# A change to a kernel

A Trainium2 kernel in Tile. Each change is traced through the code before it is run; then its result is given, and at the end why.

## The inputs

From the reference program:

~~~python
D_MODEL = 2048
BATCH = 1
SEQ = 256
DEPTH = 1
SB_HEADS = 8
SB_HEAD_DIM = 128
SB_WIDTH = SB_HEADS * SB_HEAD_DIM
Q_BLOCK = 128
S5_WIDTH = 1024
S5_GROUP = 16
S5_GROUPS = S5_WIDTH // S5_GROUP
S5_STATE = 64
ML_HEADS = 4
ML_HEAD_DIM = 256
ML_WIDTH = ML_HEADS * ML_HEAD_DIM
ML_CHUNK = 64
ML_CONV = 4
N_GROUPS = 4
EXPERTS_PER_GROUP = 8
N_EXPERTS = N_GROUPS * EXPERTS_PER_GROUP
TOP_K = 2
EXPERT_FF = 256
EPS = 1e-6
IN_SIZES = (SB_WIDTH, SB_WIDTH, SB_WIDTH,
            S5_WIDTH,
            ML_WIDTH, ML_WIDTH, ML_WIDTH, ML_WIDTH,
            ML_HEADS, ML_HEADS,
            D_MODEL, D_MODEL, D_MODEL)
IN_COLS = sum(IN_SIZES)
kernel_name = "hybrid_sb_s5_mlstm_hmoe_adaln"
~~~

The reference program's inputs, by name, type and shape:

~~~text
x: float32 [1, 256, 2048]
c: float32 [1, 2048]
norm_mix_g: float32 [1, 2048]
norm_moe_g: float32 [1, 2048]
final_g: float32 [2048]
w_ada: float32 [1, 2048, 12288]
b_ada: float32 [1, 12288]
w_in: float32 [1, 2048, 14344]
ml_conv: float32 [1, 4, 2048]
ml_i_bias: float32 [1, 4]
ml_f_bias: float32 [1, 4]
s5_lam_re: float32 [1, 64, 64]
s5_lam_im: float32 [1, 64, 64]
s5_log_dt: float32 [1, 64]
s5_b_re: float32 [1, 64, 64, 16]
s5_b_im: float32 [1, 64, 64, 16]
s5_c_re: float32 [1, 64, 16, 64]
s5_c_im: float32 [1, 64, 16, 64]
s5_d: float32 [1, 1024]
s5_w_glu: float32 [1, 1024, 1024]
p_sb: float32 [1, 1024, 2048]
p_s5: float32 [1, 1024, 2048]
p_ml: float32 [1, 1024, 2048]
w_out: float32 [1, 2048, 2048]
moe_w_group: float32 [1, 2048, 4]
moe_b_group: float32 [1, 4]
moe_w_router: float32 [1, 2048, 32]
moe_b_router: float32 [1, 32]
moe_w1: float32 [1, 32, 2048, 256]
moe_w3: float32 [1, 32, 2048, 256]
moe_w2: float32 [1, 32, 256, 2048]
~~~

## The kernel

This version passes the check below. Parts that the changes do not touch are left out, as marked.

~~~python
import math
from contextlib import ExitStack
import numpy as np
import concourse.bass as bass
import concourse.tile as tile
from concourse import mybir
from concourse._compat import with_exitstack
F32 = mybir.dt.float32
F32R = mybir.dt.float32r
I32 = mybir.dt.int32
AF = mybir.ActivationFunctionType
ALU = mybir.AluOpType
AX = mybir.AxisListType
PSUM = bass.MemoryType.PSUM
P = 128
D = 2048
T = 256
W = 1024
NE = 32
FF = 256
# ... lines 21 to 36 left out
def kernel_body(ctx: ExitStack, tc: tile.TileContext, A, out, dbg=None):
# ... lines 38 to 43 left out
    ps = pool("ps", bufs=4, space=PSUM)
    def psum(tag, name):
        return ps.tile([P, 512], F32, tag=tag, name=name)
# ... lines 47 to 73 left out
    hT = [cp.tile([P, 16, T], F32R, tag=f"H{i}", name=f"hT{i}") for i in range(2)]
    def load_raw(src_ap, shape, name, rp=None, bufs=None):
        raw = (rp or st).tile([P, 2048], F32, tag="raw", bufs=bufs, name=name)
# ... lines 77 to 86 left out
    def split(src, shape, name):
        hi = st.tile([P, 1024], F32R, tag="hi", name=name + "h")
        lo = st.tile([P, 1024], F32R, tag="lo", name=name + "l")
        names = "abc"[:len(shape)]
        kw = {names[i]: shape[i] for i in range(len(shape))}
        hv, lv = hi, lo
        if len(shape) > 1:
            pat = f"p ({' '.join(names)}) -> p {' '.join(names)}"
            hv, lv = hi.rearrange(pat, **kw), lo.rearrange(pat, **kw)
        nc.scalar.copy(out=hv, in_=src)
        nc.vector.tensor_tensor(out=lv, in0=src, in1=hv.bitcast(F32), op=ALU.subtract)
        return hv, lv
    def wsplit(src_ap, name):
        raw = load_raw(src_ap, (4, 512), name)
        parts = [split(raw[:, 2 * h:2 * h + 2, :], (2, 512), f"{name}_{h}") for h in range(2)]
        return lambda kk: (parts[kk // 2][0][:, kk % 2], parts[kk // 2][1][:, kk % 2])
    def mm3(o, lhs, rhs, start, stop, **kw):
        nc.tensor.matmul(o, lhsT=lhs[0], rhs=rhs[0], start=start, stop=False, **kw)
        nc.tensor.matmul(o, lhsT=lhs[0], rhs=rhs[1], start=False, stop=False, **kw)
        nc.tensor.matmul(o, lhsT=lhs[1], rhs=rhs[0], start=False, stop=stop, **kw)
# ... lines 107 to 110 left out
    class ChanChunk:
        def __init__(self, name, src, nk, mov, tag, evac):
            self.name, self.src, self.nj, self.mov, self.tag, self.evac = name, src, nk // 4, mov, tag, evac
        def step(self, j):
# ... lines 115 to 118 left out
            for kk in range(4):
                wh, wl = w(kk)
# ... lines 121 to 133 left out
    class TokChunk:
        def __init__(self, name, src, nk, mov, tag, evac):
            self.name, self.src, self.nj, self.mov, self.tag, self.evac = name, src, nk // 4, mov, tag, evac
        def run(self):
            b = [psum(self.tag, f"{self.name}_b{i}") for i in range(2)]
            for j in range(self.nj):
                w = wsplit(self.src(j), f"{self.name}_w{j}")
                for kk in range(4):
                    wh, wl = w(kk)
# ... lines 143 to 154 left out
    def transpose(o, i, n):
        nc.tensor.transpose(o, i, ident[:n, :n])
    def scoped(name, **kw):
        es = ExitStack()
        return es, es.enter_context(tc.tile_pool(name=name, bufs=1, reuse_waits="tile", **kw))
# ... lines 160 to 163 left out
    modc = cp.tile([P, 6, 16], F32, name="modc")
    G1 = cp.tile([P, 16], F32, name="G1")
    def ada_cols(v, acc, ncols, kcols):
        pt = psum("ms", f"adac{v}_{kcols}")
        n = ncols // 128
        for q in range(n):
            blk, kk = divmod(q, 4)
# ... lines 171 to 174 left out
    def ada_first(v, j):
        acc = pbp.tile([P, 1024], F32, tag="acc", bufs=1, name=f"acc{v}_{j}")
        a = acc[:, :512]
        for jr in range(4):
            raw = load_raw(A["w_ada"][512 * jr:512 * jr + 512, v * D + 512 * j:v * D + 512 * j + 512]
# ... lines 180 to 187 left out
    def ada_rest():
        for v in (2, 3, 4, 5):
            for half in range(2):
                acc = pbp.tile([P, 1024], F32, tag="acc", bufs=1, name=f"accr{v}_{half}")
                for jr in range(4):
                    for kp in range(2):
                        c0 = v * D + 1024 * half
                        raw = load_raw(A["w_ada"][512 * jr:512 * jr + 512, c0:c0 + 1024]
# ... lines 196 to 211 left out
        for tt in range(2):
            junk = st.tile([P, D], F32, tag="raw", name=f"junk{tt}")
            nc.scalar.activation(junk, x_sb[:, tt, :], AF.Square, accum_out=ss[:, tt:tt + 1])
        nc.scalar.activation(rstd, ss, AF.Sqrt, bias=eps_t, scale=1.0 / D)
        nc.vector.reciprocal(rstd, rstd)
        for tt in range(2):
            nc.vector.tensor_scalar(x_sb[:, tt, :], x_sb[:, tt, :], rstd[:, tt:tt + 1], None, op0=ALU.mult)
    def hT_block(j):
        sl = slice(4 * j, 4 * j + 4)
# ... lines 221 to 223 left out
        for kp in range(2):
            pt = psum("ms", f"xT{j}_{kp}").rearrange("p (k t) -> p k t", k=2)
            for q in range(2):
                kk = 2 * kp + q
# ... lines 228 to 230 left out
            for q in range(2):
                kk = 2 * kp + q
                k = 4 * j + kk
                nc.scalar.activation(h[:, kk, :], pt[:, q, :], AF.Identity, bias=modc[:, 0, k:k + 1],
                                     scale=G1[:, k:k + 1])
        nc.scalar.copy(out=hT[0][:, sl, :], in_=h)
# ... lines 237 to 239 left out
    def s5_params():
# ... lines 241 to 254 left out
        V = nc.vector
        xr, xi = t32(), t32()
        V.tensor_tensor(out=v2(xr), in0=v2(lre), in1=dtb, op=ALU.mult)
        V.tensor_tensor(out=v2(xi), in0=v2(lim), in1=dtb, op=ALU.mult)
# ... lines 259 to 276 left out
        V.tensor_tensor(out=cm1, in0=sh, in1=sh, op=ALU.mult)
# ... lines 278 to 284 left out
        V.tensor_tensor(out=em, in0=em, in1=xc, op=ALU.mult)
        V.tensor_tensor(out=mk, in0=xc, in1=xr, op=ALU.is_equal)
        V.tensor_scalar(em2, er, 1.0, None, op0=ALU.subtract)
        V.tensor_tensor(out=em, in0=em, in1=em2, op=ALU.subtract)
        V.tensor_tensor(out=em, in0=em, in1=mk, op=ALU.mult)
        V.tensor_tensor(out=em, in0=em, in1=em2, op=ALU.add)
        nr, ni, lr = t32(), t32(), t32()
        V.tensor_tensor(out=nr, in0=em, in1=cm1, op=ALU.mult)
        V.tensor_tensor(out=nr, in0=nr, in1=em, op=ALU.add)
        V.tensor_tensor(out=nr, in0=nr, in1=cm1, op=ALU.add)
        V.tensor_tensor(out=ni, in0=er, in1=sn, op=ALU.mult)
        V.tensor_scalar(lr, cm1, 1.0, None, op0=ALU.add)
        V.tensor_tensor(out=lr, in0=lr, in1=er, op=ALU.mult)
        dn, t1, cr, ci = t32(), t32(), t32(), t32()
        V.tensor_tensor(out=dn, in0=lre, in1=lre, op=ALU.mult)
        V.tensor_tensor(out=t1, in0=lim, in1=lim, op=ALU.mult)
        V.tensor_tensor(out=dn, in0=dn, in1=t1, op=ALU.add)
        V.reciprocal(dn, dn)
        V.tensor_tensor(out=cr, in0=nr, in1=lre, op=ALU.mult)
        V.tensor_tensor(out=t1, in0=ni, in1=lim, op=ALU.mult)
        V.tensor_tensor(out=cr, in0=cr, in1=t1, op=ALU.add)
        V.tensor_tensor(out=cr, in0=cr, in1=dn, op=ALU.mult)
        V.tensor_tensor(out=ci, in0=ni, in1=lre, op=ALU.mult)
        V.tensor_tensor(out=t1, in0=nr, in1=lim, op=ALU.mult)
        V.tensor_tensor(out=ci, in0=ci, in1=t1, op=ALU.subtract)
        V.tensor_tensor(out=ci, in0=ci, in1=dn, op=ALU.mult)
        pt = psum("ms", "s5c")
# ... lines 312 to 319 left out
        V.tensor_copy(out=LI, in_=pt[:, 32:64])
        V.tensor_scalar(LIn, pt[:, 32:64], -1.0, None, op0=ALU.mult)
        V.tensor_copy(out=cf, in_=pt[:, 64:128].rearrange("p (r j) -> p r j", r=2))
# ... lines 323 to 352 left out
        for r, nm in enumerate(("s5_c_re", "s5_c_im")):
# ... lines 354 to 358 left out
            for u4 in range(2):
# ... lines 360 to 362 left out
                nc.scalar.copy(out=CT[:, 4 * u4:4 * u4 + 4, r, :], in_=pt)
# ... lines 364 to 367 left out
        pt = psum("ms", "stgT")
        transpose(pt[:, :72], stg, 72)
        tapd = cp.tile([P, 72], F32, name="tapd")
        V.tensor_copy(out=tapd, in_=pt[:, :72])
        s5["tap"] = tapd[:, :64].rearrange("p (w c) -> p w c", w=4)
        s5["d"] = tapd[:, 64:72]
    def ev_copy(dst, c0, scale=None):
        def f(i, b):
            o = dst[:, c0 + 2 * i:c0 + 2 * i + 2, :]
            if scale is None:
                nc.scalar.copy(out=o, in_=b)
            else:
                nc.scalar.activation(o, b, AF.Copy, scale=scale)
        return f
    def ev_conv(dst, c0, q0):
        def f(i, b):
            for m in range(2):
# ... lines 385 to 389 left out
                for s in range(1, 4):
                    nc.vector.scalar_tensor_tensor(o[:, s:], b[:, m, :T - s], tap[:, 3 - s, col:col + 1],
                                                   o[:, s:], op0=ALU.mult, op1=ALU.add)
            o2 = dst[:, 2 * i:2 * i + 2, :]
            nc.scalar.activation(o2, o2, AF.Silu)
        return f
    def ev_tok(dst):
        def f(tt, b):
            nc.scalar.copy(out=dst[:, tt, :], in_=b)
        return f
    TB = 128
    def s5_run():
# ... lines 402 to 405 left out
        V = nc.vector
        for tb in range(T // TB):
# ... lines 408 to 410 left out
            for r in range(2):
                for u4 in range(2):
                    bank = [psum("ms", f"bub{tb}_{r}_{u4}_{q}").rearrange("p (u t) -> p u t", u=4)
                            for q in range(4)]
                    for uu in range(4):
                        ut = 4 * u4 + uu
                        for q in range(4):
                            sl = slice(32 * q, 32 * q + 32)
                            nc.tensor.matmul(bank[q][:, uu, :], lhsT=BT[sl, ut, r, :],
                                             rhs=u_sb[sl, ut, t0:t0 + TB], start=True, stop=True)
                    for q in range(4):
                        nc.scalar.copy(out=buv[:, r, 4 * u4:4 * u4 + 4, q, :], in_=bank[q])
                    yield
            for t in range(TB):
                cur = bu[:, :, :, t]
# ... lines 426 to 434 left out
                V.tensor_tensor(out=pp, in0=pp, in1=qq, op=ALU.add)
                V.tensor_tensor(out=cur, in0=cur, in1=pp, op=ALU.add)
# ... lines 437 to 440 left out
            for u4 in range(2):
                pt = psum("ms", f"yc{tb}_{u4}").rearrange("p (u t) -> p u t", u=4)
                for uu in range(4):
                    ut = 4 * u4 + uu
                    for q in range(4):
                        sl = slice(32 * q, 32 * q + 32)
# ... lines 447 to 449 left out
                for uu in range(4):
                    ut = 4 * u4 + uu
                    o = u_sb[:, ut, t0:t0 + TB]
                    V.scalar_tensor_tensor(o, o, s5["d"][:, ut:ut + 1], pt[:, uu, :], op0=ALU.mult, op1=ALU.add)
# ... lines 454 to 457 left out
        nc.scalar.copy(out=ygs[0], in_=yg)
        V.tensor_tensor(out=ygs[1], in0=yg, in1=ygs[0].bitcast(F32), op=ALU.subtract)
        s5["ygs"] = ygs
        yield
    def glu_chunk(c4, ysp):
        def ev(i, b):
            sg = pbp.tile([P, 2, T], F32, tag="sgb", bufs=2, name=f"glu{c4}_{i}")
# ... lines 465 to 467 left out
            nc.scalar.copy(out=ysp[0][:, c:c + 2, :], in_=sg)
            nc.vector.tensor_tensor(out=ysp[1][:, c:c + 2, :], in0=sg, in1=ysp[0][:, c:c + 2, :].bitcast(F32),
                                    op=ALU.subtract)
        ChanChunk(f"glu{c4}", rows_kp(A["s5_w_glu"], 512 * c4), 8, s5["ygs"], "mm", ev).run()
    ml = {}
    p1 = None
    def gates_chunk():
# ... lines 475 to 479 left out
        wh = p1.tile([P, 16, 8], F32R, name="wifh")
        wl = p1.tile([P, 16, 8], F32R, name="wifl")
        nc.scalar.copy(out=wh, in_=wif)
        nc.vector.tensor_tensor(out=wl, in0=wif, in1=wh.bitcast(F32), op=ALU.subtract)
# ... lines 484 to 486 left out
        pt = psum("ms", "gif")
        for k in range(16):
            mm3(pt[:8, :T], (wh[:, k, :], wl[:, k, :]), (hT[0][:, k, :], hT[1][:, k, :]), k == 0, k == 15)
        g8 = p1.tile([8, T], F32, name="g8")
        nc.scalar.activation(g8, pt[:8, :T], AF.Identity, bias=bias8)
# ... lines 492 to 494 left out
        V = nc.vector
        e4 = p1.tile([4, T], F32, name="e4")
        nc.scalar.activation(e4, f4, AF.Abs)
        nc.scalar.activation(e4, e4, AF.Exp, scale=-1.0)
        nc.scalar.activation(e4, e4, AF.Ln, bias=ones[:4, 0:1])
        V.scalar_tensor_tensor(f4, f4, 0.0, e4, op0=ALU.min, op1=ALU.subtract)
        on4 = cp.tile([4, T], F32, name="on4")
        nc.gpsimd.memset(on4, 1.0)
        V.tensor_tensor_scan(e4, on4, f4, 0.0, op0=ALU.mult, op1=ALU.add)
        F4 = e4
        a4 = i4
        V.tensor_tensor(out=a4, in0=i4, in1=F4, op=ALU.subtract)
        M4 = p1.tile([4, T], F32, name="M4")
        V.tensor_tensor_scan(M4, on4, a4, 0.0, op0=ALU.mult, op1=ALU.max)
        em4 = F4
        V.tensor_tensor(out=em4, in0=F4, in1=M4, op=ALU.add)
        nc.scalar.activation(em4, em4, AF.Exp, scale=-1.0)
        pa = psum("ms", "aT")
# ... lines 513 to 515 left out
        V.tensor_copy(out=acol, in_=pa[:, :8].rearrange("p (s h) -> p s h", s=2))
        ml["M4"], ml["em4"], ml["acol"] = M4, em4, acol
    SEG = ((0, 0, 256), (256, 128, 256))
    def mlstm_den(den_ps, h, hh, S):
        for s in range(2):
            o, t0, t1 = SEG[s]
            nc.tensor.matmul(den_ps[:4, t0:t1], lhsT=colsel[:, h, :], rhs=S[:, o:o + t1 - t0],
                             start=(hh == 0 and s == 0), stop=(hh == 1 and s == 1), skip_group_check=True)
    def mlstm_scores(qt, kt, h, hh):
        V = nc.vector
        pm = psum("ms", f"Mb{h}")
        nc.tensor.matmul(pm[:, :T], lhsT=sel4[:, h, :], rhs=ml["M4"], start=True, stop=True)
        E = p1.tile([P, 384], F32, tag="E", bufs=2, name=f"mlE{h}")
        for s in range(2):
            o, t0, t1 = SEG[s]
            V.tensor_scalar(E[:, o:o + t1 - t0], pm[:, t0:t1], ml["acol"][:, s, h:h + 1], 0.0,
                            op0=ALU.subtract, op1=ALU.max)
        nc.scalar.activation(E, E, AF.Exp, scale=-1.0)
        for o in (0, 256):
            V.tensor_tensor(out=E[:, o:o + 128], in0=E[:, o:o + 128], in1=le, op=ALU.mult)
        pk = psum("ms", f"kq{h}")
        for s in range(2):
            o, t0, t1 = SEG[s]
            for d in range(2):
                nc.tensor.matmul(pk[:, o:o + t1 - t0], lhsT=kt[:, 2 * hh + d, 128 * s:128 * s + 128],
                                 rhs=qt[:, 2 * hh + d, t0:t1], start=(d == 0), stop=(d == 1))
        S = p1.tile([P, 384], F32, tag="mlS", bufs=2, name=f"mlS{h}")
        V.scalar_tensor_tensor(S, pk[:, :384], 256.0 ** -0.5, E, op0=ALU.mult, op1=ALU.mult)
        return S
    def mlstm_out(h, hh, S, v_sb, o_sb, rec4, yd):
        V = nc.vector
        pn = psum("ms", f"num{h}").rearrange("p (v t) -> p v t", v=2)
        for vt in range(2):
            c0 = 256 * hh + 128 * vt
# ... lines 550 to 553 left out
        pr = psum("ms", f"rb{h}")
        nc.tensor.matmul(pr[:, :T], lhsT=sel4[:, h, :], rhs=rec4, start=True, stop=True)
        y = p1.tile([P, 2, T], F32, tag="mly", name=f"mly{h}")
        for vt in range(2):
            V.tensor_tensor(out=y[:, vt, :], in0=o_sb[:, 2 * hh + vt, :], in1=pr[:, :T], op=ALU.mult)
        V.tensor_tensor(out=y, in0=y, in1=pn, op=ALU.mult)
        nc.gpsimd.dma_start(out=yd[:, 2 * h:2 * h + 2, :], in_=y)
    def mlstm_rec(den_ps):
        V = nc.vector
        r4 = p1.tile([4, T], F32, tag="f4", name="r4")
        nc.scalar.activation(r4, den_ps[:4, :T], AF.Abs)
        V.tensor_tensor(out=r4, in0=r4, in1=ml["em4"], op=ALU.max)
        V.reciprocal(r4, r4)
        return r4
    def sb_head(h, hh, qt, kt, v_sb, yd):
        V = nc.vector
        pz = psum("ms", f"z{h}")
        for s in range(2):
            o, t0, t1 = SEG[s]
            nc.tensor.matmul(pz[:, o:o + t1 - t0], lhsT=kt[:, hh, 128 * s:128 * s + 128], rhs=qt[:, hh, t0:t1],
                             start=True, stop=True)
        z = pz[:, :384]
        l = p1.tile([P, 384], F32, tag="E", bufs=2, name=f"sbl{h}")
        nc.scalar.activation(l, z, AF.Abs)
        nc.scalar.activation(l, l, AF.Exp, scale=-1.0)
        nc.scalar.activation(l, l, AF.Ln, bias=ones[:, 0:1])
        sp = p1.tile([P, 384], F32, tag="sbs", bufs=2, name=f"sbs{h}")
        V.scalar_tensor_tensor(sp, z, 0.0, l, op0=ALU.max, op1=ALU.add)
        V.scalar_tensor_tensor(l, z, 0.0, l, op0=ALU.min, op1=ALU.subtract)
        for o in (0, 256):
            V.tensor_tensor(out=sp[:, o:o + 128], in0=sp[:, o:o + 128], in1=lt, op=ALU.mult)
        pr = psum("ms", f"rest{h}")
# ... lines 586 to 588 left out
        V.tensor_tensor(out=l, in0=l, in1=pr[:, :384], op=ALU.subtract)
# ... lines 590 to 592 left out
        py = psum("ms", f"sy{h}")
        for s in range(2):
            o, t0, t1 = SEG[s]
            nc.tensor.matmul(py[:, t0:t1], lhsT=v_sb[:, s, 128 * hh:128 * hh + 128], rhs=l[:, o:o + t1 - t0],
                             start=(s == 0), stop=(s == 1))
        y = p1.tile([P, T], F32, tag="sby", bufs=2, name=f"sby{h}")
        nc.scalar.copy(out=y, in_=py[:, :T])
# ... lines 600 to 607 left out
    early = [ChanChunk(f"u{i}", rows4(w_in, COL["u"] + 512 * i), 16, hT, "mm", ev_copy(u_sb, 4 * i))
# ... lines 609 to 618 left out
    for _ in s5g:
# ... lines 620 to 646 left out
    for i in range(2):
        mq, mk = qk_tile("mlq", i), qk_tile("mlk", i)
        for nm, t in (("mlq", mq), ("mlk", mk)):
            ChanChunk(f"{nm}{i}", rows4(w_in, COL[nm] + 512 * i), 16, hT, "mm",
                      ev_conv(t, 4 * i, 8 * (nm == "mlk"))).run()
        SS = [mlstm_scores(mq, mk, 2 * i + hh, hh) for hh in range(2)]
        mv = p1.tile([P, 2, 512], F32, tag=f"v{i}", name=f"mlv{i}")
        TokChunk(f"mlv{i}", rows4(w_in, COL["mlv"] + 512 * i), 16, hT, "mm", ev_tok(mv)).run()
        den = psum("ms", f"den{i}")
        for hh in range(2):
            mlstm_den(den, 2 * i + hh, hh, SS[hh])
        rec4 = mlstm_rec(den)
        mo = p1.tile([P, 4, T], F32, tag=f"o{i}", name=f"mlo{i}")
        ChanChunk(f"mlo{i}", rows4(w_in, COL["mlo"] + 512 * i), 16, hT, "mm", ev_sig(mo)).run()
        for hh in range(2):
            mlstm_out(2 * i + hh, hh, SS[hh], mv, mo, rec4, ymld)
    for i in range(2):
        sq, sk = qk_tile("sbq", i), qk_tile("sbk", i)
        for nm, t, sc in (("sbq", sq, 128.0 ** -0.5), ("sbk", sk, None)):
            ChanChunk(f"{nm}{i}", rows4(w_in, COL[nm] + 512 * i), 16, hT, "mm", ev_copy(t, 0, sc)).run()
        sv = p1.tile([P, 2, 512], F32, tag=f"v{i}", name=f"sbv{i}")
        TokChunk(f"sbv{i}", rows4(w_in, COL["sbv"] + 512 * i), 16, hT, "mm", ev_tok(sv)).run()
        for hh in range(4):
            todo.append(lambda h=4 * i + hh, hh=hh, sq=sq, sk=sk, sv=sv: sb_head(h, hh, sq, sk, sv, ysbd))
# ... lines 671 to 677 left out
    def ytiles(nm):
        return [pz["p"].tile([P, 8, T], F32R, tag=f"Y{i}", bufs=2, name=f"{nm}{i}") for i in range(2)]
    def yload(nm, yd):
        y = ytiles(nm)
        raw = load_raw(yd, (8, T), nm + "r")
        nc.scalar.copy(out=y[0], in_=raw)
        nc.vector.tensor_tensor(out=y[1], in0=raw, in1=y[0].bitcast(F32), op=ALU.subtract)
        return y
    def branch(bi, g, pmat, mk, late):
        ysp = None if late else mk()
        for c4 in range(4):
            sgs = []
            def ev_g(i, b, c4=c4, sgs=sgs):
                sg = pbp.tile([P, 2, T], F32, tag="sgb", bufs=2, name=f"sg{g}{c4}{i}")
                nc.scalar.activation(sg, b, AF.Sigmoid)
                sgs.append(sg)
            def ev_p(i, b, c4=c4, sgs=sgs):
# ... lines 695 to 699 left out
                else:
                    nc.vector.tensor_tensor(out=sg, in0=sg, in1=b, op=ALU.mult)
                    nc.vector.tensor_tensor(out=mt, in0=mt, in1=sg, op=ALU.add)
            ChanChunk(f"{g}{c4}", rows4(w_in, COL[g] + 512 * c4), 16, hT, "mm", ev_g).run()
            if ysp is None:
# ... lines 705 to 708 left out
            ChanChunk(f"p{g}{c4}", rows_kp(A[pmat], 512 * c4), 8, ysp, "mm", ev_p).run()
    branch(0, "g_ml", "p_ml", lambda: yload("yml", ymld), True)
    branch(1, "g_sb", "p_sb", lambda: yload("ysb", ysbd), False)
    for _ in s5r:
# ... lines 713 to 720 left out
    for _ in adag:
# ... lines 722 to 725 left out
    for c4 in range(4):
        sl = slice(4 * c4, 4 * c4 + 4)
        nc.scalar.copy(out=mh[0][:, sl, :], in_=mT[:, sl, :])
        nc.vector.tensor_tensor(out=mh[1][:, sl, :], in0=mT[:, sl, :], in1=mh[0][:, sl, :].bitcast(F32),
                                op=ALU.subtract)
# ... lines 731 to 733 left out
    V = nc.vector
    pd = pool("pd", bufs=1, reuse_waits="tile")
    x1 = pd.tile([P, 2, D], F32, name="x1")
    nc.sync.dma_start(out=x1, in_=A["x"].rearrange("(t p) d -> p t d", p=P))
    grow = dr.tile([2, D], F32, name="grow")
    def gate_row(i, v):
        nc.gpsimd.dma_start(out=grow[i].rearrange("(j q k) -> q j k", q=P, k=4),
                            in_=modc[:, v, :].rearrange("p (j k) -> p j k", k=4))
        dst = pd.tile([P, D], F32, tag="gb", name=f"gb{v}")
        nc.gpsimd.dma_start(out=dst, in_=grow[i].rearrange("(o c) -> o c", o=1).to_broadcast([P, D]))
        return dst
    gb1 = gate_row(0, 2)
    wr = pd.tile([P, 16, 36], F32, name="wr")
    for nm, n, o in (("moe_w_group", 4, 0), ("moe_w_router", 32, 4)):
        wt = pd.tile([P, 4, 4 * n], F32, tag="jk", bufs=2, name=f"{nm}_t")
        nc.gpsimd.dma_start(out=wt, in_=A[nm].rearrange("(j p k) c -> p j (k c)", p=P, k=4))
        nc.gpsimd.tensor_copy(out=wr[:, :, o:o + n], in_=wt.rearrange("p j (k c) -> p (j k) c", k=4))
    rb = pd.tile([1, 36], F32, name="rb")
    nc.gpsimd.dma_start(out=rb[:, 0:4], in_=A["moe_b_group"].rearrange("(o c) -> o c", o=1))
    nc.gpsimd.dma_start(out=rb[:, 4:36], in_=A["moe_b_router"].rearrange("(o c) -> o c", o=1))
    G2 = cp.tile([P, 16], F32, name="G2")
    V.scalar_tensor_tensor(G2, modc[:, 4, :], 1.0, gmoe.rearrange("p j k -> p (j k)"), op0=ALU.add, op1=ALU.mult)
    wg = pd.tile([P, 16, 36], F32, name="wg")
    V.tensor_tensor(out=wg, in0=wr, in1=G2[:, :, None].to_broadcast([P, 16, 36]), op=ALU.mult)
    ssp = cp.tile([P, 2, 4], F32, name="ssp")
    L2 = pd.tile([P, 36], F32, name="L2")
    def shift_logits():
        pt = psum("ms", "l2r")
        for k in range(16):
            nc.tensor.matmul(pt[:1, :36], lhsT=modc[:, 3, k:k + 1], rhs=wr[:, k, :], start=(k == 0), stop=(k == 15))
        row = pd.tile([1, 36], F32, name="l2row")
        V.tensor_tensor(out=row, in0=pt[:1, :36], in1=rb, op=ALU.add)
        pt = psum("ms", "l2b")
        nc.tensor.matmul(pt[:, :36], lhsT=ones[0:1, :], rhs=row, start=True, stop=True)
        V.tensor_copy(out=L2, in_=pt[:, :36])
    L1 = pd.tile([P, 2, 36], F32, name="L1")
    def ev_out(c4):
        def f(tt, b):
            sl = slice(512 * c4, 512 * c4 + 512)
            tmp = pd.tile([P, 512], F32, tag="jk", bufs=2, name=f"ot{c4}{tt}")
            V.tensor_tensor(out=tmp, in0=b, in1=gb1[:, sl], op=ALU.mult)
            V.tensor_tensor(out=x1[:, tt, sl], in0=x1[:, tt, sl], in1=tmp, op=ALU.add)
            sq = pd.tile([P, 512], F32, tag="sq", name=f"sq1_{c4}{tt}")
            nc.scalar.activation(sq, x1[:, tt, sl], AF.Square, accum_out=ssp[:, tt, c4:c4 + 1])
            pt = psum("ms", f"x1T{c4}{tt}").rearrange("p (k t) -> p k t", k=4)
            for kk in range(4):
                transpose(pt[:, kk, :], x1[:, tt, 512 * c4 + kk:512 * c4 + 512:4], P)
            xt = pd.tile([P, 4, 128], F32, tag="x1T", bufs=2, name=f"x1Ts{c4}{tt}")
            V.tensor_copy(out=xt, in_=pt)
            pt = psum("ms", f"logits{c4}{tt}")
            for kk in range(4):
                nc.tensor.matmul(pt[:, :36], lhsT=xt[:, kk, :], rhs=wg[:, 4 * c4 + kk, :], start=(kk == 0),
                                 stop=(kk == 3))
            if c4 == 0:
                V.tensor_copy(out=L1[:, tt, :], in_=pt[:, :36])
            else:
                V.tensor_tensor(out=L1[:, tt, :], in0=L1[:, tt, :], in1=pt[:, :36], op=ALU.add)
# ... lines 791 to 793 left out
    for c4 in range(4):
        TokChunk(f"wo{c4}", rows_kp(A["w_out"], 512 * c4), 16, mh, "mm", ev_out(c4)).run()
    def rstd_of(ssparts, nm):
        r = cp.tile([P, 2], F32, name=nm)
        V.tensor_reduce(out=r, in_=ssparts, axis=AX.X, op=ALU.add)
        nc.scalar.activation(r, r, AF.Sqrt, bias=eps_t, scale=1.0 / D)
# ... lines 800 to 803 left out
    def sm(shape, nm):
        return pd.tile(shape, F32, name=nm)
    lg = sm([P, 2, 36], "lg")
    for tt in range(2):
        V.scalar_tensor_tensor(lg[:, tt, :], L1[:, tt, :], r2[:, tt:tt + 1], L2, op0=ALU.mult,
                               op1=ALU.add)
    G = lg[:, :, 0:4]
    E = lg[:, :, 4:36].rearrange("p t (g e) -> p t g e", g=4)
    def first_max(src, n, iot, nm):
        mx = sm([P, 2], nm + "mx")
        V.tensor_reduce(out=mx, in_=src, axis=AX.X, op=ALU.max)
        oh = sm([P, 2, n], nm + "oh")
        mn = sm([P, 2], nm + "mn")
        V.tensor_tensor(out=oh, in0=src, in1=mx[:, :, None].to_broadcast([P, 2, n]), op=ALU.is_equal)
        V.scalar_tensor_tensor(oh, oh, -100.0, iot[:, None, :].to_broadcast([P, 2, n]), op0=ALU.mult, op1=ALU.add)
        V.tensor_reduce(out=mn, in_=oh, axis=AX.X, op=ALU.min)
        V.tensor_tensor(out=oh, in0=oh, in1=mn[:, :, None].to_broadcast([P, 2, n]), op=ALU.is_equal)
        return mx, oh
    gm, oh = first_max(G, 4, iota4, "g")
    prk = psum("ms", "rank")
    nc.tensor.matmul(prk[:, 0:4], lhsT=lt, rhs=oh[:, 0, :], start=True, stop=True)
    nc.tensor.matmul(prk[:, 4:8], lhsT=ones, rhs=oh[:, 0, :], start=True, stop=False)
    nc.tensor.matmul(prk[:, 4:8], lhsT=lt, rhs=oh[:, 1, :], start=False, stop=True)
    xs = [cp.tile([P, 2, D], F32R, tag=f"H{i}", name=f"xs{i}") for i in range(2)]
    def xs_piece(tt, c):
        sl = slice(1024 * c, 1024 * c + 1024)
        nc.scalar.activation(xs[0][:, tt, sl], x1[:, tt, sl], AF.Copy, scale=r2[:, tt:tt + 1])
        V.scalar_tensor_tensor(xs[1][:, tt, sl], x1[:, tt, sl], r2[:, tt:tt + 1], xs[0][:, tt, sl].bitcast(F32),
                               op0=ALU.mult, op1=ALU.subtract)
    xs_piece(0, 0)
    rk4 = sm([P, 2, 4], "rk4")
    V.tensor_tensor(out=rk4, in0=prk[:, :8].rearrange("p (t g) -> p t g", t=2), in1=oh, op=ALU.mult)
    rank = sm([P, 2], "rank_t")
    V.tensor_reduce(out=rank, in_=rk4, axis=AX.X, op=ALU.add)
    sel = pd.tile([P, 2, 4, 128], F32R, name="sel")
    def sel_group(g):
        for tt in range(2):
            V.tensor_scalar(sel[:, tt, g, :], iota, rank[:, tt:tt + 1], oh[:, tt, g:g + 1], op0=ALU.is_equal,
                            op1=ALU.mult)
    sel_group(0)
# ... lines 844 to 873 stand in the diff
    gw = sm([P, 2], "gw")
    V.tensor_reduce(out=gw, in_=ex, axis=AX.X, op=ALU.add)
    V.reciprocal(gw, gw)
    eg4 = sm([P, 2, 8, 4], "eg4")
    V.tensor_tensor(out=eg4, in0=E.rearrange("p t g e -> p t e g"),
                    in1=oh[:, :, None, :].to_broadcast([P, 2, 8, 4]), op=ALU.mult)
    eg = sm([P, 2, 8], "eg")
    V.tensor_reduce(out=eg, in_=eg4, axis=AX.X, op=ALU.add)
    v1, oh1 = first_max(eg, 8, iota8, "e1")
    e2 = sm([P, 2, 8], "e2")
    V.scalar_tensor_tensor(e2, oh1, -3.0e38, eg, op0=ALU.mult, op1=ALU.add)
    v2, oh2 = first_max(e2, 8, iota8, "e2_")
    dd = sm([P, 2], "dd")
    V.tensor_tensor(out=dd, in0=v2, in1=v1, op=ALU.subtract)
    nc.scalar.activation(dd, dd, AF.Exp)
    w1t = sm([P, 2], "w1t")
    V.tensor_scalar(w1t, dd, 1.0, None, op0=ALU.add)
    V.reciprocal(w1t, w1t)
    V.tensor_tensor(out=w1t, in0=w1t, in1=gw, op=ALU.mult)
    V.tensor_tensor(out=dd, in0=dd, in1=w1t, op=ALU.mult)
    V.tensor_tensor(out=oh1, in0=oh1, in1=w1t[:, :, None].to_broadcast([P, 2, 8]), op=ALU.mult)
    V.tensor_tensor(out=oh2, in0=oh2, in1=dd[:, :, None].to_broadcast([P, 2, 8]), op=ALU.mult)
    within = sm([P, 2, 8], "within")
    V.tensor_tensor(out=within, in0=oh1, in1=oh2, op=ALU.add)
    gg = pd.tile([P, 4, 8], F32, name="gg")
    def slot_gates(g):
        pg = psum("ms", f"gg{g}")
        for tt in range(2):
            nc.tensor.matmul(pg[:, :8], lhsT=sel[:, tt, g, :].bitcast(F32), rhs=within[:, tt, :],
                             start=(tt == 0), stop=(tt == 1))
        V.tensor_copy(out=gg[:, g, :], in_=pg[:, :8])
    def sel_T(g):
        pt = psum("ms", f"selT{g}")
        for tt in range(2):
            transpose(pt[:, 128 * tt:128 * tt + 128], sel[:, tt, g, :].bitcast(F32), P)
        o = pd.tile([P, T], F32R, tag="selT", bufs=2, name=f"selTs{g}")
        nc.scalar.copy(out=o, in_=pt[:, :T])
        return o
# ... lines 912 to 914 left out
    cnt_ps = psum("ms", "cnt")
    for tt in range(2):
        nc.tensor.matmul(cnt_ps[:1, 0:4], lhsT=ones[:, 0:1], rhs=oh[:, tt, :], start=(tt == 0), stop=(tt == 1))
    big = pd.tile([1, 4], F32, name="big")
    cnt2 = pd.tile([1, 2], F32, name="cnt2")
    V.tensor_reduce(out=cnt2[:, 0:1], in_=cnt_ps[:1, 0:4], axis=AX.X, op=ALU.max)
    V.tensor_scalar(big, cnt_ps[:1, 0:4], 128.5, 8.0, op0=ALU.is_ge, op1=ALU.mult)
    V.tensor_tensor(out=big, in0=big, in1=iota4[:1], op=ALU.mult)
    V.tensor_reduce(out=cnt2[:, 1:2], in_=big, axis=AX.X, op=ALU.max)
    cnti = pd.tile([1, 2], I32, name="cnti")
    V.tensor_copy(out=cnti, in_=cnt2)
    nraw = [0]
    def moe_raw(name):
        nraw[0] += 1
        rp = st if nraw[0] % 5 in (0, 2, 4) else pd
        return rp.tile([P, 2048], F32, tag="raw", bufs=3 if rp is st else 2, name=name)
    def moe_w13(e, j):
        raw = moe_raw(f"w13_{e}_{j}").rearrange("p (w k f) -> p w k f", w=2, k=4)
        for wi, nm in enumerate(("moe_w1", "moe_w3")):
            nc.sync.dma_start(out=raw[:, wi], in_=A[nm][e, 512 * j:512 * j + 512, :]
                              .rearrange("(p k) f -> p k f", k=4))
        parts = [split(raw[:, :, 2 * h:2 * h + 2, :].rearrange("p w k f -> p k w f"), (2, 2, 256),
                       f"w13_{e}_{j}_{h}") for h in range(2)]
# ... lines 938 to 988 stand in the diff
        V.tensor_tensor(out=t, in0=py[c], in1=gb2[:, sl], op=ALU.mult)
        nc.scalar.copy(out=yh[0][:, sl], in_=t)
        V.tensor_tensor(out=yh[1][:, sl], in0=t, in1=yh[0][:, sl].bitcast(F32), op=ALU.subtract)
    def combine(lhs, rhs, nm, c, after=None):
        sl = slice(512 * c, 512 * c + 512)
        for tt in range(2):
            pt = psum("ms", f"sc{nm}{tt}{c}")
            for i, r in enumerate(rhs):
                nc.tensor.matmul(pt, lhsT=lhs[:, 128 * tt:128 * tt + 128], rhs=r[:, sl],
                                 start=(i == 0), stop=(i == len(rhs) - 1))
            V.tensor_tensor(out=x1[:, tt, sl], in0=x1[:, tt, sl], in1=pt, op=ALU.add)
            if after is not None:
                after(c, tt, sl)
    def overflow():
        load = dict(min_val=0, skip_runtime_bounds_check_because="counted in the kernel")
        _, (nmax,) = nc.values_load_multi_w_load_instructions(cnti[0:1, 0:1], max_val=T, **load)
        with tc.If(nmax > 128):
            _, (e0,) = nc.values_load_multi_w_load_instructions(cnti[0:1, 1:2], engines=[mybir.EngineType.SP],
                                                                max_val=24, **load)
            rk2 = pd.tile([P, 2], F32, name="rk2")
            V.tensor_scalar(rk2, rank, 128.0, None, op0=ALU.subtract)
            so = pd.tile([P, 2, 128], F32R, tag="x1T", bufs=2, name="so")
            for tt in range(2):
                V.tensor_scalar(so[:, tt, :], iota, rk2[:, tt:tt + 1], None, op0=ALU.is_equal)
            soT = pd.tile([P, T], F32, tag="x1T", bufs=2, name="soT")
            pt = psum("ms", "soTp")
            for tt in range(2):
                transpose(pt[:, 128 * tt:128 * tt + 128], so[:, tt, :].bitcast(F32), P)
            nc.scalar.copy(out=soT, in_=pt[:, :T])
            go = pd.tile([P, 8], F32, name="go")
            pt = psum("ms", "gop")
# ... lines 1020 to 1023 left out
            xo = pd.tile([P, 16, P], F32, tag="XG0", bufs=2, name="xo")
            for k in range(16):
                c0 = 512 * (k // 4) + k % 4
                pt = psum("ms", f"xo{k}")
                for i in range(2):
                    for tt in range(2):
                        nc.tensor.matmul(pt[:, :128], lhsT=xs[i][:, tt, c0:c0 + 509:4], rhs=so[:, tt, :],
                                         start=(i == 0 and tt == 0), stop=(i == 1 and tt == 1))
                nc.scalar.activation(xo[:, k, :], pt[:, :128], AF.Identity, bias=modc[:, 3, k:k + 1],
                                     scale=G2[:, k:k + 1])
            py2 = [psum("mm", f"yo{c}") for c in range(4)]
            for el in range(8):
                ph = psum("ms", f"ho{el}")
                for j in range(4):
                    raw = st.tile([P, 2048], F32, tag="raw", name=f"o13_{el}_{j}")
                    rv = raw.rearrange("p (w k f) -> p w k f", w=2, k=4)
                    for wi, nm in enumerate(("moe_w1", "moe_w3")):
                        nc.sync.dma_start(out=rv[:, wi], in_=A[nm][bass.ds(e0 + el, 1), 512 * j:512 * j + 512, :]
                                          .rearrange("o (p k) f -> p (o k) f", k=4))
                    for kk in range(4):
                        k = 4 * j + kk
                        nc.tensor.matmul(ph, lhsT=xo[:, k, :], rhs=rv[:, :, kk, :], start=(k == 0), stop=(k == 15))
                s1 = pd.tile([P, FF], F32, tag="s1", bufs=2, name=f"so1_{el}")
                nc.scalar.activation(s1, ph[:, :FF], AF.Silu)
                V.scalar_tensor_tensor(s1, ph[:, FF:], go[:, el:el + 1], s1, op0=ALU.mult, op1=ALU.mult)
                pt = psum("ms", f"hoT{el}")
                for f in range(2):
                    transpose(pt[:, 128 * f:128 * f + 128], s1[:, 128 * f:128 * f + 128], P)
                ho = pd.tile([P, 2, P], F32, tag="hh0", bufs=2, name=f"ho_{el}")
                nc.scalar.copy(out=ho, in_=pt[:, :T].rearrange("p (f s) -> p f s", f=2))
                for f in range(2):
                    raw = st.tile([P, 2048], F32, tag="raw", name=f"o2_{el}_{f}")
                    nc.sync.dma_start(out=raw, in_=A["moe_w2"][bass.ds(e0 + el, 1), 128 * f:128 * f + 128, :]
                                      .rearrange("o p n -> p (o n)"))
                    for c in range(4):
                        nc.tensor.matmul(py2[c], lhsT=ho[:, f, :], rhs=raw[:, 512 * c:512 * c + 512],
                                         start=(el == 0 and f == 0), stop=(el == 7 and f == 1))
            yo = pd.tile([P, D], F32, tag="XG1", bufs=2, name="yo")
            for c in range(4):
                V.tensor_tensor(out=yo[:, 512 * c:512 * c + 512], in0=py2[c], in1=gb2[:, 512 * c:512 * c + 512],
# ... lines 1064 to 1090 stand in the diff
    ss3 = cp.tile([P, 2, 4], F32, name="ss3")
# ... lines 1092 to 1098 stand in the diff
    r3 = rstd_of(ss3, "r3")
    for tt in range(2):
        for h in range(2):
            sl = slice(1024 * h, 1024 * h + 1024)
            V.scalar_tensor_tensor(x1[:, tt, sl], x1[:, tt, sl], r3[:, tt:tt + 1], fg[:, sl], op0=ALU.mult,
                                   op1=ALU.mult)
            nc.sync.dma_start(out=out[128 * tt:128 * tt + 128, sl], in_=x1[:, tt, sl])
_SHAPES = dict(
    x=(T, D), c=(D,), norm_mix_g=(D,), norm_moe_g=(D,), final_g=(D,), w_ada=(D, 6 * D), b_ada=(6 * D,),
    w_in=(D, 14344), ml_conv=(4, 2 * W), ml_i_bias=(4,), ml_f_bias=(4,), s5_lam_re=(64, 64), s5_lam_im=(64, 64),
    s5_log_dt=(64,), s5_b_re=(64, 64, 16), s5_b_im=(64, 64, 16), s5_c_re=(64, 16, 64), s5_c_im=(64, 16, 64),
    s5_d=(W,), s5_w_glu=(W, W), p_sb=(W, D), p_s5=(W, D), p_ml=(W, D), w_out=(D, D), moe_w_group=(D, 4),
    moe_b_group=(4,), moe_w_router=(D, 32), moe_b_router=(32,), moe_w1=(NE, D, FF), moe_w3=(NE, D, FF),
    moe_w2=(NE, FF, D))
def kernel(**inputs):
    import concourse.bacc as bacc
    from concourse.bass_utils import run_bass_kernel_spmd
    nc = bacc.Bacc("TRN2", target_bir_lowering=False, num_devices=1)
    arrays, args = {}, {}
    for name, shape in list(_SHAPES.items()) + [("consts", (P, CONST_COLS))]:
# ... lines 1119 to 1122 left out
    out = nc.dram_tensor("out_0_dram", (T, D), F32, kind="ExternalOutput").ap()
# ... lines 1124 to 1126 left out
    return r.results[0]["out_0_dram"].reshape(1, T, D)
~~~

## The check

Each version is built for the chip and then run in the instruction-level simulator with its race detector on. The run must end, and the outputs must be finite and agree with the reference within bounds. A version can fail by a data race, a semaphore race, a deadlock, NaN or inf, wrong values, a read of memory that it has not written, or a refusal by the build. The simulator fills memory that was never written with NaN and refuses most reads of bytes that still belong to an earlier tile. Tile gives a tile its slot at its first write; tiles of one tag take their slots in the order in which the code first writes them, while other ready work may be reordered; a deadlock over slots is found when the kernel is built.

## Change 1, to the kernel above

~~~diff
--- before.py
+++ after.py
@@ -844,30 +844,31 @@
     xs_piece(1, 0)
     xs_piece(0, 1)
     xs_piece(1, 1)
-    def gather(g):
-        XG = [pd.tile([P, 16, P], F32R, tag=f"XG{i}", bufs=2, name=f"XG{i}_{g}") for i in range(2)]
-        for j in range(4):
-            pt = psum("ms", f"xg{g}{j}").rearrange("p (k s) -> p k s", k=4)
-            for kk in range(4):
-                for i in range(2):
-                    for tt in range(2):
-                        nc.tensor.matmul(pt[:, kk, :], lhsT=xs[i][:, tt, 512 * j + kk:512 * j + 512:4],
-                                         rhs=sel[:, tt, g, :], start=(i == 0 and tt == 0),
-                                         stop=(i == 1 and tt == 1))
-            h = pd.tile([P, 4, P], F32, tag="x1T", bufs=2, name=f"hg{g}{j}")
-            for kk in range(4):
-                k = 4 * j + kk
-                if kk % 2 == 0:
-                    nc.scalar.activation(h[:, kk, :], pt[:, kk, :], AF.Identity, bias=modc[:, 3, k:k + 1],
-                                         scale=G2[:, k:k + 1])
-                else:
-                    V.tensor_scalar(h[:, kk, :], pt[:, kk, :], G2[:, k:k + 1], modc[:, 3, k:k + 1], op0=ALU.mult,
-                                    op1=ALU.add)
-            xh, xl = (XG[i][:, 4 * j:4 * j + 4, :] for i in range(2))
-            nc.scalar.copy(out=xh, in_=h)
-            V.tensor_tensor(out=xl, in0=h, in1=xh.bitcast(F32), op=ALU.subtract)
-        return XG
-    XG = gather(0)
+    def gather_tiles(g):
+        return [pd.tile([P, 16, P], F32R, tag=f"XG{i}", bufs=2, name=f"XG{i}_{g}") for i in range(2)]
+    def gather(XG, g, j):
+        pt = psum("ms", f"xg{g}{j}").rearrange("p (k s) -> p k s", k=4)
+        for kk in range(4):
+            for i in range(2):
+                for tt in range(2):
+                    nc.tensor.matmul(pt[:, kk, :], lhsT=xs[i][:, tt, 512 * j + kk:512 * j + 512:4],
+                                     rhs=sel[:, tt, g, :], start=(i == 0 and tt == 0),
+                                     stop=(i == 1 and tt == 1))
+        h = pd.tile([P, 4, P], F32, tag="x1T", bufs=2, name=f"hg{g}{j}")
+        for kk in range(4):
+            k = 4 * j + kk
+            if kk % 2 == 0:
+                nc.scalar.activation(h[:, kk, :], pt[:, kk, :], AF.Identity, bias=modc[:, 3, k:k + 1],
+                                     scale=G2[:, k:k + 1])
+            else:
+                V.tensor_scalar(h[:, kk, :], pt[:, kk, :], G2[:, k:k + 1], modc[:, 3, k:k + 1], op0=ALU.mult,
+                                op1=ALU.add)
+        xh, xl = (XG[i][:, 4 * j:4 * j + 4, :] for i in range(2))
+        nc.scalar.copy(out=xh, in_=h)
+        V.tensor_tensor(out=xl, in0=h, in1=xh.bitcast(F32), op=ALU.subtract)
+    XG = gather_tiles(0)
+    for j in range(4):
+        gather(XG, 0, j)
     ex = sm([P, 2, 4], "ex")
     V.tensor_tensor(out=ex, in0=G, in1=gm[:, :, None].to_broadcast([P, 2, 4]), op=ALU.subtract)
     nc.scalar.activation(ex, ex, AF.Exp)
@@ -938,51 +939,51 @@
         def get(kk):
             return tuple(parts[kk // 2][i][:, kk % 2].rearrange("p w f -> p (w f)") for i in range(2))
         return get
-    def expert_in(e, XG):
-        g, el = divmod(e, 8)
-        ph = psum("ms", f"h{e}")
-        for j in range(4):
-            w = moe_w13(e, j)
+    class Expert:
+        def __init__(self, e, XG):
+            self.e, self.XG = e, XG
+            self.g, self.el = divmod(e, 8)
+            self.ph = psum("ms", f"h{e}")
+        def step_in(self, j):
+            w = moe_w13(self.e, j)
             for kk in range(4):
                 k = 4 * j + kk
-                mm3(ph, (XG[0][:, k, :], XG[1][:, k, :]), w(kk), k == 0, k == 15)
-        s1 = pd.tile([P, FF], F32, tag="s1", bufs=2, name=f"s1_{e}")
-        nc.scalar.activation(s1, ph[:, :FF], AF.Silu)
-        V.scalar_tensor_tensor(s1, ph[:, FF:], gg[:, g, el:el + 1], s1, op0=ALU.mult, op1=ALU.mult)
-        pt = psum("ms", f"hT{e}")
-        for f in range(2):
-            transpose(pt[:, 128 * f:128 * f + 128], s1[:, 128 * f:128 * f + 128], P)
-        hh = [pd.tile([P, 2, 128], F32R, tag=f"hh{i}", bufs=2, name=f"hh{i}_{e}") for i in range(2)]
-        pv = pt[:, :256].rearrange("p (f s) -> p f s", f=2)
-        nc.scalar.copy(out=hh[0], in_=pv)
-        V.tensor_tensor(out=hh[1], in0=pv, in1=hh[0].bitcast(F32), op=ALU.subtract)
-        return hh
-    def expert_out(e, hh, py):
-        el = e % 8
-        w = []
-        for f in range(2):
+                mm3(self.ph, (self.XG[0][:, k, :], self.XG[1][:, k, :]), w(kk), k == 0, k == 15)
+        def hidden(self):
+            e, ph = self.e, self.ph
+            s1 = pd.tile([P, FF], F32, tag="s1", bufs=2, name=f"s1_{e}")
+            nc.scalar.activation(s1, ph[:, :FF], AF.Silu)
+            V.scalar_tensor_tensor(s1, ph[:, FF:], gg[:, self.g, self.el:self.el + 1], s1, op0=ALU.mult, op1=ALU.mult)
+            self.s1 = s1
+        def hidden_T(self):
+            e, s1 = self.e, self.s1
+            pt = psum("ms", f"hT{e}")
+            for f in range(2):
+                transpose(pt[:, 128 * f:128 * f + 128], s1[:, 128 * f:128 * f + 128], P)
+            self.hh = hh = [pd.tile([P, 2, 128], F32R, tag=f"hh{i}", bufs=2, name=f"hh{i}_{e}") for i in range(2)]
+            pv = pt[:, :256].rearrange("p (f s) -> p f s", f=2)
+            nc.scalar.copy(out=hh[0], in_=pv)
+            V.tensor_tensor(out=hh[1], in0=pv, in1=hh[0].bitcast(F32), op=ALU.subtract)
+        def step_out(self, f, py):
+            e, el, hh = self.e, self.el, self.hh
             raw = moe_raw(f"w2_{e}_{f}")
             nc.sync.dma_start(out=raw, in_=A["moe_w2"][e, 128 * f:128 * f + 128, :])
-            w.append(raw)
-        for f in range(2):
             for half in range(2):
-                wh, wl = split(w[f][:, 1024 * half:1024 * half + 1024], (1024,), f"w2s_{e}_{f}_{half}")
+                wh, wl = split(raw[:, 1024 * half:1024 * half + 1024], (1024,), f"w2s_{e}_{f}_{half}")
                 for c in range(2):
                     sl = slice(512 * c, 512 * c + 512)
                     mm3(py[2 * half + c], (hh[0][:, f], hh[1][:, f]), (wh[:, sl], wl[:, sl]),
                         el == 0 and f == 0, el == 7 and f == 1)
-    def last_out(e, hh, py):
-        w = []
-        for half in range(2):
+        def last_out(self, half, py):
+            e, hh = self.e, self.hh
             raw = moe_raw(f"w2_{e}_{half}").rearrange("p (f c) -> p f c", f=2)
             nc.sync.dma_start(out=raw, in_=A["moe_w2"][e, :, 1024 * half:1024 * half + 1024]
                               .rearrange("(f p) c -> p f c", p=P))
-            w.append(raw)
-        for c in range(4):
-            sl = slice(512 * (c % 2), 512 * (c % 2) + 512)
-            wh, wl = split(w[c // 2][:, :, sl], (2, 512), f"w2s_{e}_{c}")
-            for f in range(2):
-                mm3(py[c], (hh[0][:, f], hh[1][:, f]), (wh[:, f], wl[:, f]), False, f == 1)
+            for c in (2 * half, 2 * half + 1):
+                sl = slice(512 * (c % 2), 512 * (c % 2) + 512)
+                wh, wl = split(raw[:, :, sl], (2, 512), f"w2s_{e}_{c}")
+                for f in range(2):
+                    mm3(py[c], (hh[0][:, f], hh[1][:, f]), (wh[:, f], wl[:, f]), False, f == 1)
     def evac(yh, g, py, c):
         sl = slice(512 * c, 512 * c + 512)
         t = pd.tile([P, 512], F32, tag="jk", bufs=2, name=f"yt{g}_{c}")
@@ -1064,27 +1065,47 @@
                                 op=ALU.mult)
             for c in range(4):
                 combine(soT, [yo], "o", c)
-    pend = None
-    for g in range(4):
-        py = [psum("mm", f"y{g}_{c}") for c in range(4)]
-        cur, XGn = XG, None
-        for el in range(8):
-            e = 8 * g + el
-            hh = expert_in(e, cur)
-            (last_out if e == NE - 1 else expert_out)(e, hh, py)
-            if el == 0 and pend is not None:
+    def ytiles2(g):
+        return [pd.tile([P, D], F32R, tag=f"Y{i}", name=f"yh{i}_{g}") for i in range(2)]
+    XGs = {0: XG}
+    ex = Expert(0, XG)
+    ex.step_in(0)
+    pend = py = None
+    for e in range(NE):
+        g, el = divmod(e, 8)
+        for j in range(1, 4):
+            ex.step_in(j)
+            if e in (8, 16):
+                for c in ((0, 1), (2,), (3,))[j - 1]:
+                    evac(pend, g - 1, py, c)
+        ex.hidden()
+        if el == 0:
+            py = [psum("mm", f"y{g}_{c}") for c in range(4)]
+            if g > 0:
                 sT = sel_T(g - 1)
-                for c in range(4):
-                    combine(sT, pend, str(g - 1), c)
-            if el == 4 and g < 3:
+        if el in (1, 2) and g > 0:
+            for c in (2 * el - 2, 2 * el - 1):
+                combine(sT, pend, str(g - 1), c)
+        if 3 <= el <= 6 and g < 3:
+            if el == 3:
+                XGs[g + 1] = gather_tiles(g + 1)
                 slot_gates(g + 1)
-                XG = gather(g + 1)
-        if g < 3:
-            pend = [pd.tile([P, D], F32R, tag=f"Y{i}", name=f"yh{i}_{g}") for i in range(2)]
+            gather(XGs[g + 1], g + 1, el - 3)
+        cur = ex
+        if e not in (23, 31):
+            ex = Expert(e + 1, XGs[(e + 1) // 8])
+            ex.step_in(0)
+        cur.hidden_T()
+        for f in range(2):
+            (cur.last_out if e == NE - 1 else cur.step_out)(f, py)
+        if el == 7 and g < 3:
+            pend = ytiles2(g)
+        if e == 23:
             for c in range(4):
                 evac(pend, g, py, c)
-        if g == 2:
             overflow()
+            ex = Expert(24, XGs[3])
+            ex.step_in(0)
     sT = sel_T(3)
     fg = pd.tile([P, D], F32, tag="XG0", bufs=2, name="fg")
     nc.gpsimd.dma_start(out=fg, in_=A["final_g"].rearrange("(o c) -> o c", o=1).to_broadcast([P, D]))
@@ -1092,7 +1113,7 @@
     def square(c, tt, sl):
         sq = pd.tile([P, 512], F32, tag="sq", name=f"sq{tt}{c}")
         nc.scalar.activation(sq, x1[:, tt, sl], AF.Square, accum_out=ss3[:, tt, c:c + 1])
-    pend = [pd.tile([P, D], F32R, tag=f"Y{i}", name=f"yh{i}_3") for i in range(2)]
+    pend = ytiles2(3)
     for c in range(4):
         evac(pend, 3, py, c)
         combine(sT, pend, "3", c, square)
~~~

### Trace

1. The diff, in order.
 - Hunk 1: `gather(g)` becomes `gather_tiles(g)` (tags XG0/XG1, bufs=2) plus `gather(XG, g, j)`, one quarter per call (PSUM tag "ms", SBUF tag x1T).
 - Hunk 2: `expert_in`/`expert_out`/`last_out` become class `Expert`. `ph` is tag "ms", `s1` tag s1, `hh` tags hh0/hh1. The w2 loads now happen one at a time.
 - Hunk 3: the expert loop is flat over e. Expert e+1's `step_in(0)` precedes expert e's `hidden_T`. `evac` of groups 0 and 1 moves into e=8 and 16, `combine` is spread over el 1 and 2, and the gather over el 3..6. The name `ex` is rebound.
 - Hunk 4: the last `pend` comes from `ytiles2(3)`.

2. Gather of group 0. `XG = gather_tiles(0)`, then `for j in range(4): gather(XG, 0, j)`. For each j the four `kk` columns of `pt` get four matmuls each, start at (i,tt)=(0,0), stop at (1,1), exactly as before. `xh, xl` cover `4*j:4*j+4`, so j=0..3 fills all 16 k. The generator's `XG` and `j` are parameters, so no stale binding is read. All 16 k of XG[0] and XG[1] are written before the first expert.

3. Name `ex`. It is first a [P,2,4] tile, read by `V.tensor_reduce(out=gw, in_=ex, ...)`, and only much later rebound by `ex = Expert(0, XG)`. Does a printed closure called after that use it? `overflow`, `evac`, `combine`, `slot_gates` and `sel_T` do not name it. This closes. The methods of `Expert` reach `psum`, `pd`, `gg`, `V`, `A` and `moe_w13` through the enclosing function, which a class body permits.

4. The hidden accumulation. For e=0, `step_in(0)` issues k=0..3, with `k == 0` as start. Iteration e=0 runs j=1,2,3, giving k=4..15 with stop at 15. At the end of e=0, `ex = Expert(1, XGs[0])` runs k=0..3, and iteration 1 continues at j=1. For e=22, expert 23 is made with XGs[2]. At e=23 the `not in (23, 31)` test skips creation, and `ex = Expert(24, XGs[3]); ex.step_in(0)` follows `overflow()`. At e=31 none is made. Every expert gets j=0..3 once.

5. Could the start flag of another matmul clear the bits of a half-finished `ph`? Between `step_in(0)` and `step_in(1)` of expert e+1 come the `hT` transposes and the `py` matmuls of expert e. The Trainium skill's PSUM page says that a `first_mm` clears bits over the whole 2 KiB bank on the written quadrants. `psum` makes each tile [P, 512] F32, which is one bank, and `ph` stays live until `hidden`. The other tiles are therefore in other banks and its bits survive.

6. PSUM capacity. The pool has bufs=4, with the tags "ms" and "mm": 8 banks, unchanged. In the expert loop outside the If block, the most crowded "ms" stretch is the end of an iteration. `ph_e` is last read in `hidden`, ahead of gather or combine. Then `ph_{e+1}` is written first, then `hT_e`. `hT_e` needs `s1_e`, already produced, and is released by the `hh` copies. `ph_{e+1}` needs only weights and XG. One slot held over an iteration leaves three for `xg`, `sc`, `selT`, `gg` and `hT`, each of which is evacuated by instructions that do not need a later "ms" tile. No slot cycle forms.

7. The `py` banks, tag "mm".
 - e=0: the `py` handles are made at el==0 and first written in `step_out(0, py)` with start `el == 0 and f == 0`. Stop comes at e=7, f=1.
 - e=8: with `py` still group 0, j=1 evacuates c=0,1, j=2 c=2, j=3 c=3. Only after `ex.hidden()` does `py = [psum("mm", f"y{g}_{c}") ...]` rebind, and its first write is in that iteration's `step_out`.
 - Is `evac` reached before `py` is replaced? Yes, the j loop stands above the rebinding.
 - e=16: the same with group 1. e=23: `evac(pend, 2, py, c)` for all four stands before `overflow()`, so its four `yo` tiles in "mm" can find slots. e=24 takes new handles.

 All four banks are evacuated exactly once per group; group 3's are evacuated in the tail.

8. Slots of Y0/Y1, bufs=1 in pd. `pend = ytiles2(0)` is made at e=7, written at e=8, and read by `combine` at e=9 (c=0,1, since 2*1-2=0) and e=10 (c=2,3). Group 1's tiles are first written at e=16, after those reads. Group 2's are written at e=23 and read at e=25,26; group 1's were read at e=17,18. Group 3's are written in the tail. Each `combine` reads `r[:, sl]` for a c already evacuated. `sT` is set at el==0 and read at el 1 and 2; `sel_T(2)` comes at e=24, outside the If. This closes, and the group labels g-1 match `pend` each time.

9. XG slots, bufs=2. Group 1's are made at e=3 and filled by e=6 (`el - 3` = 0..3). Expert 8 is made at the end of e=7 and reads XGs[1], all written. Group 2's first write is at e=11, when XGs[0] has had its last read at e=7. Group 3's is at e=19, with XGs[1] last read at e=15. In `overflow`, `xo` (XG0) and `yo` (XG1) need the second slot; XGs[2] was last read in e=23's `step_in(3)`, before the If. After it XGs[3] remains and `fg` takes the other slot. No cycle.

10. Gates. `slot_gates(g + 1)` now runs at el 3, before the `hidden` of that group's first expert. It reads `sel[:, tt, g, :]` and `within`. `sel` for groups 1 to 3 and `slot_gates(0)` are not in printed lines; lines 912 to 914 are left out. The loop that formerly asked for them at el 4 now asks at el 3, and the printed lines between hold no writer of `sel`, so the earlier position passes no producer.

11. `step_out`: does holding one raw at a time make a wait loop? `raw` f=0 is loaded, split into halves 0 and 1 and multiplied; then f=1 follows. Fewer raws are held open than before. `py[2*half+c]` covers 0..3 for both f, start only at el 0 f 0, stop at el 7 f 1. `moe_raw` still picks its pool by count mod 5, and every raw is read only by splits that follow it directly.

12. `last_out(half, py)` gets f in 0,1 as `half`: `for c in (2 * half, 2 * half + 1)` gives 0,1 then 2,3. The raw holds [p, f, 1024], and `sl` uses `c % 2`. Start is False: the banks were opened at e=24 in `step_out`. Stop is f==1. All four banks close.

13. `s1` and `hh`, bufs=2. `s1_e` is written in `hidden`, read in `hidden_T` of the same iteration; `hh` is read in `step_out` right after. `cur = ex` is taken before the new expert is bound, so `cur.s1` is expert e's. Operands are unchanged: `ph` is the only PSUM tensor input of the `scalar_tensor_tensor`, and `gg` is a pointer scalar, which the PSUM page leaves out of that limit.

14. The If block. Does an open accumulation or a half-used tile cross it? `ph` 24 starts after it, and group 2's `py` closed at e=23. `pend` (group 2) and XGs[3] cross it as complete SBUF tiles, read-only afterwards. `x1` additions for groups 1, overflow and 2 follow one another on the same slices through Tile's tracked dependencies, and the order of the sum is unchanged.

15. Weighing. No fault was met. The riskiest new access is `evac(pend, g - 1, py, c)` inside the j loop at e=8 and 16, reading banks whose handle is about to be rebound; `py = [...]` under `if el == 0`, after `ex.hidden()`, closes it. Second is the half-accumulated `ph_{e+1}` kept across other PSUM work, closed by its own bank and by steps 4 to 6. The omitted lines leave a small remainder. The forecast is that the version passes.

Verdict before the run: it passes the check (chance of passing: 91 in 100).

### Result

The version passed the check.

## Why change 1 passed

A near version deadlocked:

~~~text
DeadlockException: Deadlock detected!
Tile soTp_16102 (needed by I-16092, BassTileConditionalBlock from kernel.py::1006) is waiting for a slot of tag 'ms' of pool 'ps' (bufs=4); only 1 of that tag's slots is held (by h24_15923), but this control-flow block can't start until as many are free as its body uses.
Tile w2_25_0_16839 (needed by I-16840, InstDMACopy from kernel.py::970) is waiting for a slot of tag 'raw' of pool 'pd' (bufs=2); all of that tag's slots are held by w13_25_2_16743, w2_24_1_16698.
If the tiles on a line above must be live at the same time, raise bufs= for their tag or give some of them another tag.
  line 1142, in kernel: with tile.TileContext(nc) as tc:
~~~

From that version to this one:

~~~diff
--- before.py
+++ after.py
@@ -1074,19 +1074,14 @@
     for e in range(NE):
         g, el = divmod(e, 8)
-        done = el == 0 and g > 0
-        if done:
-            pend = ytiles2(g - 1)
         for j in range(1, 4):
             ex.step_in(j)
-            if done:
+            if e in (8, 16):
                 for c in ((0, 1), (2,), (3,))[j - 1]:
                     evac(pend, g - 1, py, c)
-        if e == 24:
-            overflow()
         ex.hidden()
         if el == 0:
             py = [psum("mm", f"y{g}_{c}") for c in range(4)]
-        if done:
-            sT = sel_T(g - 1)
+            if g > 0:
+                sT = sel_T(g - 1)
         if el in (1, 2) and g > 0:
             for c in (2 * el - 2, 2 * el - 1):
@@ -1098,5 +1093,5 @@
             gather(XGs[g + 1], g + 1, el - 3)
         cur = ex
-        if e + 1 < NE:
+        if e not in (23, 31):
             ex = Expert(e + 1, XGs[(e + 1) // 8])
             ex.step_in(0)
@@ -1104,4 +1099,12 @@
         for f in range(2):
             (cur.last_out if e == NE - 1 else cur.step_out)(f, py)
+        if el == 7 and g < 3:
+            pend = ytiles2(g)
+        if e == 23:
+            for c in range(4):
+                evac(pend, g, py, c)
+            overflow()
+            ex = Expert(24, XGs[3])
+            ex.step_in(0)
     sT = sel_T(3)
     fg = pd.tile([P, D], F32, tag="XG0", bufs=2, name="fg")
~~~

The riskiest place is the `tc.If(nmax > 128)` block in `overflow()`. The rule comes from the message: a control-flow block "can't start until as many are free as its body uses". The body writes many "ms" tiles (`soTp`, `gop`, `xo{k}`, `ho{el}`, `hoT{el}`), and the pool has bufs=4.

In the near version `overflow()` stood at e == 24, after `ex.step_in(j)` for j = 1..3 and before `ex.hidden()`. The accumulator `h24_15923` therefore held one of the four slots. The instructions that read and free it, in `hidden()`, come after the block in the code, so block and release waited on each other. Likely `s1_24` could not go first because the body also writes tag "s1". The line about `w2_25_0_16839` and the "raw" slots is likely a consequence: `w2_24_1_16698` cannot be freed before expert 24's `hh`.

Here `if e not in (23, 31):` leaves expert 24 uncreated at e == 23, and `overflow()` comes before `ex = Expert(24, XGs[3])`. `h23` has been read in `hidden()` and `hT23` in `hidden_T()`, so every "ms" slot can become free. The four `evac(pend, g, py, c)` calls before the block free the "mm" slots that `yo{c}` needs. The version before the change likewise called `overflow()` between groups, with no hidden accumulator open.

The trace in hindsight. The forecast was right. Steps 4, 7 and 14 carry it: expert 24 is created after `overflow()`, and "mm" is evacuated before it. Step 14 asks only about accumulation and half-used tiles; it never states that the block needs its "ms" slots free together, so the real risk is closed only partly.

Step 6 is false in "leaves three for `xg`, `sc`, `selT`, `gg` and `hT`": `xg`, `sc`, `selT` and `gg` are written after `hidden()` of e and before `Expert(e + 1, ...)`, so in code order no hidden accumulator holds a slot then. Only `hT` shares the tag with one.

Step 10 leans on left-out lines for the `sel` groups 1 to 3; the pass settles that for the simulator. It settles nothing about the chip.

To carry over. When tiles are software-pipelined across iterations around a `tc.If`, check for each tag the body uses that no tile whose release is coded after the block still holds a slot the body needs.
